# A change to a kernel

A Trainium2 kernel in Tile. Each change is traced through the code before it is run; then its result is given, and at the end why.

## The inputs

From the reference program:

~~~python
D_MODEL = 1024
BATCH = 1
SEQ = 512
DEPTH = 1
MIX_WIDTH = 512
FOX_HEAD_DIM = 64
FOX_HEADS = MIX_WIDTH // FOX_HEAD_DIM
FOX_BLOCK = 128
HGRN_KEY_DIM = 64
HGRN_HEADS = MIX_WIDTH // HGRN_KEY_DIM
HGRN_VAL_DIM = MIX_WIDTH // HGRN_HEADS
HGRN_CHUNK = 64
RWKV_HEAD_DIM = 64
RWKV_HEADS = MIX_WIDTH // RWKV_HEAD_DIM
RWKV_DECAY_RANK = 64
RWKV_ICLR_RANK = 64
RWKV_VRES_RANK = 32
RWKV_GATE_RANK = 128
RWKV_LN_EPS = 64e-5
N_BRANCH = 3
D_FF = 2816
CONV_WIDTH = 3
NORM_EPS = 1e-6
MASK_VALUE = -1e30
LOG_FLOOR = 1e-30
FOX_SIZES = (MIX_WIDTH, MIX_WIDTH, MIX_WIDTH, FOX_HEADS)
HGRN_SIZES = (MIX_WIDTH, MIX_WIDTH, MIX_WIDTH, MIX_WIDTH)
RWKV_SIZES = (MIX_WIDTH, MIX_WIDTH, MIX_WIDTH, RWKV_DECAY_RANK, RWKV_ICLR_RANK, RWKV_GATE_RANK)
GATE_SIZES = (D_MODEL, D_MODEL, D_MODEL)
GROUP_SIZES = (sum(FOX_SIZES), sum(HGRN_SIZES), sum(RWKV_SIZES), sum(GATE_SIZES))
N_IN = sum(GROUP_SIZES)
kernel_name = 'hybrid_fox_hgrn2_rwkv7_block'
_first_inputs = setup_inputs
~~~

The reference program's inputs, by name, type and shape:

~~~text
x: float32 [1, 512, 1024]
c: float32 [1, 1024]
w_ada: float32 [1, 1024, 6144]
b_ada: float32 [1, 6144]
norm1_g: float32 [1, 1024]
norm2_g: float32 [1, 1024]
w_in: float32 [1, 1024, 8456]
fox_b_f: float32 [1, 8]
fox_q_gain: float32 [1, 64]
fox_k_gain: float32 [1, 64]
hgrn_lb: float32 [1, 512]
hgrn_o_gain: float32 [1, 64]
rwkv_mu: float32 [1, 1792]
rwkv_w0: float32 [1, 512]
rwkv_w2: float32 [1, 64, 512]
rwkv_a0: float32 [1, 512]
rwkv_a2: float32 [1, 64, 512]
rwkv_g2: float32 [1, 128, 512]
rwkv_k_k: float32 [1, 512]
rwkv_k_a: float32 [1, 512]
rwkv_r_k: float32 [1, 8, 64]
rwkv_ln_w: float32 [1, 512]
rwkv_ln_b: float32 [1, 512]
rwkv_vres_down: float32 [0, 1024, 32]
rwkv_vres_mu: float32 [0, 32]
rwkv_v0: float32 [0, 512]
rwkv_v2: float32 [0, 32, 512]
w_branch: float32 [1, 3, 512, 1024]
w_out: float32 [1, 1024, 1024]
w_up: float32 [1, 1024, 5632]
conv_w: float32 [1, 3, 5632]
conv_b: float32 [1, 5632]
w_down: float32 [1, 2816, 1024]
~~~

## The kernel

This version passes the check below. Parts that the changes do not touch are left out, as marked.

~~~python
import math
from contextlib import ExitStack
import concourse.bass as bass
import concourse.tile as tile
from concourse import mybir
from concourse._compat import with_exitstack
F32 = mybir.dt.float32
F32R = mybir.dt.float32r
I32 = mybir.dt.int32
AF = mybir.ActivationFunctionType
ALU = mybir.AluOpType
AX = mybir.AxisListType
PSUM = bass.MemoryType.PSUM
DRAM = bass.MemoryType.DRAM
D, S, W, DFF = 1024, 512, 512, 2816
FOX0, HG0, RW0, GA0 = 0, 1544, 3592, 5384
EXPM = math.exp(-0.5)
CONST_COLS = [("ident", 128), ("gmask0", 128), ("gmask1", 128), ("bones", 128),
              ("hind32", 32), ("half16", 2), ("half32", 2), ("id64", 64), ("sel8", 8), ("i16", 256), ("causal", 512)]
CONST_OFF, _o = {}, 0
for _n, _w in CONST_COLS:
    CONST_OFF[_n] = (_o, _o + _w)
    _o += _w
NCONST = _o
LEVELS = (1, 2, 4, 8, 16, 32)
ROWS = [("b_ada", 48), ("norm1_g", 8), ("norm2_g", 8), ("rwkv_mu", 14), ("rwkv_w0", 4), ("rwkv_a0", 4),
        ("rwkv_k_k", 4), ("rwkv_k_a", 4), ("rwkv_r_k", 4), ("rwkv_ln_w", 4), ("rwkv_ln_b", 4),
        ("hgrn_lb", 4), ("fox_q_gain", 1), ("fox_k_gain", 1), ("hgrn_o_gain", 1), ("fox_b_f", 1)]
ROW_OFF, _o = {}, 0
for _n, _w in ROWS:
    ROW_OFF[_n] = _o
    _o += _w
NROWS = _o
NFIRST = 56
@with_exitstack
def block_kernel(ctx: ExitStack, tc: tile.TileContext, I, out, dbg=None, upto=99):
    nc = tc.nc
    sync, v, s, g, pe = nc.sync, nc.vector, nc.scalar, nc.gpsimd, nc.tensor
    P = 128
    cp = ctx.enter_context(tc.tile_pool(name="c", bufs=1))
    hp = ctx.enter_context(tc.tile_pool(name="h", bufs=1))
    wp = ctx.enter_context(tc.tile_pool(name="w", bufs=3))
    bp = ctx.enter_context(tc.tile_pool(name="b", bufs=1))
    dp = ctx.enter_context(tc.tile_pool(name="d", bufs=1, space=DRAM))
    psm = ctx.enter_context(tc.tile_pool(name="psm", bufs=3, space=PSUM))
    psb = ctx.enter_context(tc.tile_pool(name="psb", bufs=5, space=PSUM))
    NP2 = 66
    WB = (3, 6, 6)
    LO_POOL = 3
    ET = mybir.EngineType
    MAN = None
    LAT = (0.7, 2.0)
    MORDER = (1, 0, 2)
    cnt = [0]
    def nm(n):
        cnt[0] += 1
        return f"{n}_{cnt[0]}"
    def T2(n, shape=(P, 512), dt=F32):
        return bp.tile(list(shape), dt, tag="p2", bufs=NP2, name=nm(n))
    def small(n, shape, bufs=2):
        return bp.tile(list(shape), F32, tag="sm_" + n, bufs=bufs, name=nm(n))
    clk = [0.0]
    def mm(o, lhsT, rhs, start=True, stop=True):
        n = rhs.free_size() if hasattr(rhs, "free_size") else math.prod(rhs.shape[1:])
        if rhs.dtype == F32R:
            clk[0] += n / 2400
        else:
            half = (0.5 if lhsT.shape[0] <= 64 else 1.0) * (0.25 if math.prod(lhsT.shape[1:]) <= 32 else 1.0)
            clk[0] += half * max(0.17, n / 600)
        return pe.matmul(o, lhsT=lhsT, rhs=rhs, start=start, stop=stop)
    def transpose(o, i, idn):
        clk[0] += 0.11 if i.shape[0] > 64 else 0.07
        pe.transpose(o, i, idn)
    avail = {}
    def need(*keys):
        for k in keys:
            while k not in avail:
                yield None
        t = max(avail[k][0] for k in keys) - clk[0]
        if t > 0:
            yield t
        return [avail[k][1] for k in keys]
    def post(key, val, lat=0.0):
        avail[key] = (clk[0] + lat, val)
    def run(streams):
        live = [[gen, 0.0, False] for gen in streams]
        while live:
            done = False
            for st in live:
                if st[1] > clk[0] + 1e-9:
                    continue
                c0, n0 = clk[0], len(avail)
                try:
                    lat = next(st[0])
                except StopIteration:
                    live.remove(st)
                    done = True
                    break
                if lat is None and c0 == clk[0] and n0 == len(avail):
                    continue
                lat = lat or 0.0
                st[1] = clk[0] + (lat * LAT[0] + LAT[1] if lat else 0.0)
                done = True
                break
            if not done:
# ... lines 106 to 108 left out
    def PSM():
        return psm.tile([P, 512], F32, tag="mm", name=nm("mm"))
    def PSB():
        return psb.tile([P, 512], F32, tag="br", name=nm("br"))
    def dump(name, ap_sb, ap_dram):
        if dbg is not None and name in dbg:
            sync.dma_start(ap_dram(dbg[name]), ap_sb)
    def bc(ap, axis, shape):
        return ap.unsqueeze(axis).broadcast_to(list(shape))
    def as3(t, b):
        return t.rearrange("p (a b) -> p a b", b=b)
    ET = mybir.EngineType
    if MAN:
        ctx.enter_context(tc.manual_schedule(engines=MAN))
    con = cp.tile([P, NCONST], F32, name="con")
    lmask = cp.tile([P, 6, 64], I32, name="lmask")
    last = {}
    def behind(key, emit):
        if key in last:
            with tc.issue_after(last[key]):
                r = emit()
        else:
            r = emit()
        last[key] = r.ins
        return r
    def first_dma(o, i):
        behind("dma", lambda: sync.dma_start(o, i))
    crow = cp.tile([8, P], F32, name="crow")
    first_dma(crow, I["c"].rearrange("l (a b) -> (l a) b", b=P))
    first_dma(con[:, 0:P], I["consts"][:, 0:P])
    def K(n):
        a, b = CONST_OFF[n]
        return con[:, a:b]
    ident = K("ident")
    neghalf = cp.tile([P, 64], F32, name="neghalf")
    g.memset(neghalf, -0.5)
    ones = cp.tile([P, P], F32, name="ones")
    g.memset(ones, 1.0)
    cols = cp.tile([P, NROWS], F32, name="cols")
    def C(n, j=0, k=1):
        o = ROW_OFF[n] + j
        return cols[:, o:o + k]
    def load_rows(names, first):
        q = first_dma if first else g.dma_start
        rows = T2("rows", [P, P])
        if not first:
            g.memset(rows, 0.0)
        base = 0 if first else NFIRST
        for n, w in names:
            o = ROW_OFF[n] - base
            src = I[n]
            if n == "fox_b_f":
                q(rows[o:o + 1, 0:8], src)
            elif w == 1:
                for hh in range(2):
                    q(rows[o:o + 1, hh * 64:hh * 64 + 64], src)
            else:
                src = src.rearrange("l (a b) -> (l a) b", b=128) if n != "rwkv_r_k" else src.rearrange(
                    "l (a e) d -> (l a) (e d)", e=2)
                q(rows[o:o + w, :], src)
        return rows
    def put_rows(rows, first):
        a, b = (0, NFIRST) if first else (NFIRST, NROWS)
        ps = PSB()
        pe.transpose(ps[:, 0:b - a], rows[0:b - a, :], ident[0:b - a, 0:b - a])
        v.tensor_copy(cols[:, a:b], ps[:, 0:b - a])
    modc = cp.tile([P, 48], F32, name="modc")
    def ada_load(j, start=False):
        raws = []
        for k in range(8):
            raw = T2("ada")
            (first_dma if start else sync.dma_start)(raw, I["w_ada"][0, k * P:(k + 1) * P, j * 512:(j + 1) * 512])
            raws.append(raw)
        return raws
    rows1 = load_rows(ROWS[2:], False)
    ada_raw = {2: ada_load(2, True)}
    rows0 = load_rows(ROWS[:2], True)
    ada_raw[0] = ada_load(0, True)
    xt = [[T2("x") for _ in range(2)] for _ in range(4)]
    for tt in range(4):
        for hf in range(2):
            first_dma(xt[tt][hf], I["x"][0, tt * P:(tt + 1) * P, hf * 512:(hf + 1) * 512])
    ada_raw[3] = ada_load(3, True)
    w_in = I["w_in"][0]
    first_tiles = [RW0 + 12 * P, RW0 + 4 * P, RW0]
    fraw = []
    for c0 in first_tiles:
        raw = wp.tile([P, 4, P], F32, tag="raw", bufs=WB[0], name=nm("raw"))
        first_dma(raw, w_in[0:512, c0:c0 + P].rearrange("(k p) n -> p k n", p=P))
        fraw.append(raw)
    ada_raw[1] = ada_load(1, True)
    for i, c0 in enumerate(first_tiles):
        raw = wp.tile([P, 4, P], F32, tag="raw", bufs=WB[0], name=nm("raw"))
        first_dma(raw, w_in[512:1024, c0:c0 + P].rearrange("(k p) n -> p k n", p=P))
        fraw.append(raw)
    first_dma(con[:, P:], I["consts"][:, P:])
    first_dma(lmask, I["masks"].rearrange("p (a b) -> p a b", b=64))
    ps0 = PSB()
    pe.transpose(ps0[:, 0:8], crow, ident[0:8, 0:8])
    ccol = small("ccol", [P, 8], 1)
    v.tensor_copy(ccol, ps0[:, 0:8])
    cs = small("cs", [P, 8], 1)
    s.activation(cs, ccol, AF.Sigmoid)
    v.tensor_tensor(out=cs, in0=cs, in1=ccol, op=ALU.mult)
    cb = cp.tile([P, 8, 32], F32, name="cb")
    v.tensor_copy(cb, bc(cs, 2, [P, 8, 32]))
    sel = cp.tile([P, 1], F32, name="sel")
    v.tensor_reduce(out=sel, in_=ident.rearrange("p (a b) -> p a b", b=32)[:, :, 0], axis=AX.X, op=ALU.add)
    def ada_put(j, ps):
        v.tensor_tensor(out=modc[:, 4 * j:4 * j + 4], in0=ps[:, 0:4], in1=C("b_ada", 4 * j, 4), op=ALU.add)
    def ada_first(j):
        ps = PSM()
        for k in range(8):
            q = k % 4
            mm(ps[32 * q:32 * q + 32, :], cb[:, k, :], ada_raw[j][k], k < 4, k >= 4)
        part = T2("adap")
        s.activation(part, ps, AF.Copy)
        ps = PSM()
        for q in range(4):
            last["ada"] = mm(ps[:, q:q + 1], part[:, q * P:(q + 1) * P], sel).ins
        ada_put(j, ps)
    def rstd_of(ss, n, eps, dst, w):
        g.tensor_scalar(out=dst, in0=ss, scalar1=1.0 / n, scalar2=eps, op0=ALU.mult, op1=ALU.add)
        g.tensor_tensor(out=dst, in0=dst, in1=neghalf[:, :w], op=ALU.pow)
    hhi = hp.tile([P, 8, 512], F32R, tag="hhi", name="hhi")
    hlo = hp.tile([P, 8, 512], F32R, tag="hlo", name="hlo")
    def normed(xs):
        ss = small("ss", [P, 2], 4)
        for hf in range(2):
            junk = T2("junk")
            last["sq"] = s.activation(junk, xs[hf], AF.Square, accum_out=ss[:, hf:hf + 1]).ins
        v.tensor_tensor(out=ss[:, 0:1], in0=ss[:, 0:1], in1=ss[:, 1:2], op=ALU.add)
        r = small("r", [P, 1], 4)
        rstd_of(ss[:, 0:1], D, 1e-6, r, 1)
        pair = []
        for hf in range(2):
            t = T2("xn")
            last["xn"] = v.tensor_scalar_mul(t, xs[hf], r).ins
            pair.append(t)
        return pair
    def modulation(sc, gname, sc_j, ks):
        v.scalar_tensor_tensor(out=sc[:, ks], in0=modc[:, sc_j + ks.start:sc_j + ks.stop], scalar=1.0,
                               in1=C(gname, ks.start, ks.stop - ks.start), op0=ALU.add, op1=ALU.mult)
    def turned(xn, tts, k):
        ps = PSB()
        for i, tt in enumerate(tts):
            pe.transpose(ps[:, i * P:(i + 1) * P], xn[tt][k // 4][:, (k % 4) * P:(k % 4 + 1) * P], ident)
        return ps
    def modulated(ps, tts, k, sc, sh_j, hi, lo):
        n = len(tts) * P
        tsl = slice(tts[0] * P, tts[0] * P + n)
        hf32 = T2("hf")
        last["mod"] = s.activation(hf32[:, :n], ps[:, :n], AF.Identity, bias=modc[:, sh_j + k:sh_j + k + 1], scale=sc[:, k:k + 1]).ins
        last["hi"] = v.tensor_copy(hi[:, k, tsl], hf32[:, :n]).ins
        v.tensor_tensor(out=lo[:, k, tsl], in0=hf32[:, :n], in1=hi[:, k, tsl].bitcast(F32), op=ALU.subtract)
    nld = [0]
    def split(raw, shape, leng):
        hi = wp.tile(list(shape), F32R, tag="whi", bufs=WB[1], name=nm("whi"))
        lo = wp.tile(list(shape), F32R, tag="wlo", bufs=WB[2], name=nm("wlo"))
        s.activation(hi, raw, AF.Copy)
        (g if leng == "g" else v).tensor_tensor(out=lo, in0=raw, in1=hi.bitcast(F32), op=ALU.subtract)
        return hi, lo
    def load(src, r0, nr, c0, ncol):
        nld[0] += 1
        sh = [P, nr // P, ncol]
        raw = wp.tile(sh, F32, tag="raw", bufs=WB[0], name=nm("raw"))
        sync.dma_start(raw, src[r0:r0 + nr, c0:c0 + ncol].rearrange("(k p) n -> p k n", p=P))
        return split(raw, sh, "g" if nld[0] % LO_POOL == 0 else "v")
    def load4(src, c0, hf):
        hi, lo = load(src, hf * 512, 512, c0, P)
        return [(hi[:, k, :], lo[:, k, :]) for k in range(4)]
    def load8(src, c0):
        return load4(src, c0, 0) + load4(src, c0, 1)
    def mm3(ps, lh, ll, rh, rl, first, last):
        mm(ps, lh, rh, first, False)
        mm(ps, lh, rl, False, False)
        mm(ps, ll, rh, False, last)
    ALLT = list(range(4))
    put_rows(rows0, True)
    ada_first(2)
    ada_first(0)
    xn = [normed(xt[tt]) for tt in range(4)]
    tps = [turned(xn, ALLT, k) for k in range(4)]
    sc1 = small("sc1", [P, 8], 1)
    modulation(sc1, "norm1_g", 8, slice(0, 4))
    for k in range(4):
        modulated(tps[k], ALLT, k, sc1, 0, hhi, hlo)
    fw = []
    for i, raw in enumerate(fraw[:3]):
        with tc.issue_after(last["sq"]), tc.issue_after(last["hi" if i else "xn"]):
            hi, lo = split(raw, [P, 4, P], "v")
        fw.append([(hi[:, k, :], lo[:, k, :]) for k in range(4)])
    fps = []
    ada_first(3)
    tps = [turned(xn, ALLT, k) for k in range(4, 8)]
    ada_first(1)
    modulation(sc1, "norm1_g", 8, slice(4, 8))
    for k in range(4, 8):
        modulated(tps[k - 4], ALLT, k, sc1, 0, hhi, hlo)
    for i in range(3):
        fps.append(PSM())
        for k in range(4):
            mm3(fps[i], fw[i][k][0], fw[i][k][1], hhi[:, k, :], hlo[:, k, :], k == 0, False)
        with tc.issue_after(last["hi"]), tc.issue_after(last["mod"]):
            hi, lo = split(fraw[3 + i], [P, 4, P], "v")
        fw[i] += [(hi[:, k, :], lo[:, k, :]) for k in range(4)]
    with tc.issue_after(last["ada"]):
        put_rows(rows1, False)
    for k in range(8):
        dump("h", hhi[:, k, :].bitcast(F32), lambda d: d[k * P:(k + 1) * P, :])
    HS = [slice(0, 64), slice(64, 128)]
    def chunk_tokens(src, dst):
        ps = PSB()
        for tt in range(4):
            transpose(ps[:, tt * P:(tt + 1) * P], src[:, tt * P:(tt + 1) * P], ident)
        for par in range(2):
            pv = ps[HS[par]].rearrange("p (c e b) -> p c e b", e=2, b=64)
            for hh in range(2):
                for d in dst:
                    s.activation(d(hh, par), pv[:, :, hh, :], AF.Copy)
    def chunk_channels(src):
        ps = PSB()
        for i in range(4):
            transpose(ps[:, i * P:(i + 1) * P], src[:, 2 * i:2 * i + 2, :].rearrange("p a b -> p (a b)"), ident)
        pv = ps.rearrange("p (i e t) -> p i e t", e=2, t=64)
        return [(hh, par, pv[HS[par], :, hh, :]) for hh in range(2) for par in range(2)]
    def by_par(t, hh, par):
        return t[HS[hh]].rearrange("p (i two t) -> p i two t", two=2, t=64)[:, :, par, :]
    def head_rstd(pss, n, eps, dst):
        v.tensor_scalar(out=dst, in0=pss, scalar1=1.0 / n, scalar2=eps, op0=ALU.mult, op1=ALU.add)
        g.tensor_tensor(out=dst, in0=dst, in1=neghalf[:, :dst.shape[-1]], op=ALU.pow)
    def head_spread(rn):
        rnx = T2("rnx")
        v.tensor_copy(as3(rnx, 64), bc(rn, 2, [P, 8, 64]))
        return rnx
    def head_bcast(rnx):
        psr = PSB()
        for tt in range(4):
            transpose(psr[:, tt * P:(tt + 1) * P], rnx[:, tt * P:(tt + 1) * P], ident)
        return psr
    def head_sums(sqs, sums=None):
        n = len(sqs) * P
        ps = PSB()
        for i, sq in enumerate(sqs):
            for q in range(4):
                mm(ps[32 * q:32 * q + 32, i * P:(i + 1) * P], ones[:, 0:32] if sums else K("hind32"), sq[:, q * P:(q + 1) * P])
        t = T2("hs")
        v.tensor_copy(t[:, :n], ps[:, :n])
        yield 0.6
        ps = PSB()
# ... lines 359 to 365 left out
    omlb = small("omlb", [P, 4])
    v.tensor_tensor(out=lbm, in0=C("hgrn_lb", 0, 4), in1=C("hgrn_lb", 0, 4), op=ALU.subtract)
    s.activation(lbe, lbm, AF.Exp)
    v.reciprocal(lbr, lbe)
    v.tensor_tensor(out=lbr, in0=lbr, in1=lbe, op=ALU.mult)
    v.tensor_tensor(out=lb, in0=lbr, in1=lbr, op=ALU.subtract)
    v.tensor_scalar(out=omlb, in0=lb, scalar1=-1.0, scalar2=1.0, op0=ALU.mult, op1=ALU.add)
    def split_y(y):
        hi, lo = T2("yhi", dt=F32R), T2("ylo", dt=F32R)
        s.activation(hi, y, AF.Copy)
        g.tensor_tensor(out=lo, in0=y, in1=hi.bitcast(F32), op=ALU.subtract)
        return hi, lo
    def hgrn(gi):
        sig, q = yield from need(("hf", gi), ("hq", gi))
        gate = T2("gate")
        v.tensor_scalar(out=gate, in0=sig, scalar1=omlb[:, gi:gi + 1], scalar2=lb[:, gi:gi + 1],
# ... lines 382 to 399 left out
        fa = T2("fta")
        for li, m in enumerate(LEVELS):
            ps = PSB()
            for c in range(8):
# ... lines 404 to 417 left out
        V = T2("V", [P, 8, 64])
# ... lines 419 to 423 left out
        ps = PSB()
# ... lines 425 to 433 left out
        ps = PSB()
        for c in range(8):
            for hh in range(2):
                o = ps[HS[hh], c * 64:(c + 1) * 64]
                if c > 0:
                    mm(o, qf[HS[hh], c * 64:(c + 1) * 64], mt[HS[hh], c, :], True, False)
                mm(o, a[HS[hh], c, :], V[HS[hh], c, :], c == 0, True)
        osq = T2("osq")
        s.activation(osq, ps, AF.Square)
# ... lines 443 to 447 left out
        on = T2("on", [P, 8, 64])
# ... lines 449 to 457 left out
    def hgrn_evac(n, gi, ps):
        if n == "hf":
            t = T2("sig")
            s.activation(t, ps, AF.Sigmoid)
        elif n == "hi":
            t = T2("vi")
            s.activation(t, ps, AF.Copy)
        else:
            t, sg = T2(n), T2("sg")
# ... lines 467 to 472 left out
    ncum = dp.tile([2, 8, 512], F32, name="ncum")
# ... lines 474 to 476 left out
    g.memset(wf, 0.0)
    s.dma_start(wf[:, :, 0:8], w_in[:, 1536:1544].rearrange("(k p) n -> p k n", p=P))
    def fox_decay():
        ps = PSB()
        for ip, part in enumerate((hhi, hlo)):
            for k in range(8):
                q = k % 4
                mm(ps[32 * q:32 * q + 32, :], wf[:, k, :], part[:, k, :].bitcast(F32), ip == 0 and k < 4,
                   ip == 1 and k >= 4)
        fp = T2("fp")
        s.activation(fp, ps, AF.Copy)
        yield 1.0
        ps = PSB()
# ... lines 490 to 497 left out
        yield 2.0
        v.scalar_tensor_tensor(out=z, in0=z, scalar=0.0, in1=nz, op0=ALU.min, op1=ALU.subtract)
        one = T2("one", [8, 512])
        g.memset(one, 1.0)
# ... lines 502 to 507 left out
    def fox_evac(n, gi, ps):
        raw = T2(n)
        s.activation(raw, ps, AF.Copy)
        post((n, gi), raw, 1.0)
    def fox(gi):
        rn = small("qkr", [P, 2, 4, 2])
# ... lines 514 to 522 left out
        QK = []
# ... lines 524 to 541 left out
        ps = PSB()
        for tt in range(4):
            transpose(ps[:, tt * P:(tt + 1) * P], vc[:, tt * P:(tt + 1) * P], ident)
        V = T2("fv")
        s.activation(V, ps, AF.Copy)
        yield 1.5
        y = T2("yf")
        for tt in range(4):
            n = (tt + 1) * P
            PTs, Ls = [], []
            for hh in range(2):
                QT, KT = QK[hh], QK[2 + hh]
                ps = PSB()
                mm(ps[:, :n], QT[:, tt * P:(tt + 1) * P], KT[:, :n])
                L = T2("L")
# ... lines 557 to 574 left out
            for hh in range(2):
# ... lines 576 to 578 left out
                PT = T2("PT")
                if hh:
                    s.activation(PT[:, :n], pt[:, :n], AF.Copy)
                else:
                    v.tensor_copy(PT[:, :n], pt[:, :n])
# ... lines 584 to 586 left out
            for st in range(tt + 1):
                for hh in range(2):
                    mm(psy[HS[hh], 0:P], V[:, st * P + hh * 64:st * P + hh * 64 + 64], PTs[hh][:, st * P:(st + 1) * P],
                       st == 0, st == tt)
            s.activation(y[:, tt * P:n], psy[:, 0:P], AF.Copy)
            yield 0.0
        yield 0.5
# ... lines 594 to 596 left out
    for n in ("rwkv_w2", "rwkv_a2"):
        raw, hi, lo = T2("w2", [64, 512]), T2("w2h", dt=F32R), T2("w2l", [64, 512], F32R)
        sync.dma_start(raw, I[n][0])
        for hh in range(2):
            s.activation(hi[HS[hh]], raw, AF.Copy)
# ... lines 602 to 605 left out
    ones64 = cp.tile([P, 64], F32, name="ones64")
# ... lines 607 to 611 left out
    def rwkv_evac(n, j, ps):
        t = T2(n)
        s.activation(t, ps, AF.Identity, scale=omu[:, j:j + 1], bias=0.0)
        v.scalar_tensor_tensor(out=t[:, 1:], in0=ps[:, :511], scalar=C("rwkv_mu", j), in1=t[:, 1:],
                               op0=ALU.mult, op1=ALU.add)
        lat = 1.8
        if n == "rwa":
            s.activation(t[0:64, :], t[0:64, :], AF.Tanh)
            lat = 2.5
        if n == "rg":
            s.activation(t, t, AF.Sigmoid)
            lat = 2.5
        if n == "rwa":
            ll = []
            for hh in range(2):
                st = T2("lst", dt=F32R)
                s.activation(st[0:64], t[HS[hh]], AF.Copy)
                tz = t[0:64]
                if hh:
                    tz = T2("tz", [64, 512])
                    v.tensor_copy(tz, t[64:128])
                v.tensor_tensor(out=st[64:128], in0=tz, in1=st[0:64].bitcast(F32), op=ALU.subtract)
                ll.append(st)
            t, lat = ll, 5.0
        post((n, j % 4 if j < 12 else 0), t, lat)
    def f2(ap):
        return ap.rearrange("p a b -> p (a b)")
    def dview(t, off, dims):
        flat = t if len(t.shape) == 1 else t.rearrange("a b -> (a b)")
        base = flat[0:1]
        return bass.AP(base.tensor, base.offset + off, dims)
    def rwkv_a(gi):
# ... lines 644 to 647 left out
        def lowrank(ps, i):
            mm(ps, w2s[i][0][:, gs], L1[i], True, False)
            mm(ps, w2s[i][1][:, gs], L1[i][0:64, :], False, True)
# ... lines 651 to 658 left out
        sq = T2("ksq")
        s.activation(sq, kx, AF.Square, scale=C("rwkv_k_k", gi))
# ... lines 661 to 689 left out
        AR, BK = [], []
        for hf in range(2):
# ... lines 692 to 702 left out
        rk = T2("rk")
        v.scalar_tensor_tensor(out=rk, in0=rx, scalar=C("rwkv_r_k", gi), in1=kx, op0=ALU.mult, op1=ALU.mult)
        yield 3.0
        G, BT = [[None, None], [None, None]], []
        Ld = T2("Ld", [P, 8, 64])
        for hf in range(2):
            for hh in range(2):
                hs = HS[hh]
                ps = PSB()
                for cl in range(4):
                    mm(ps[:, cl * P:(cl + 1) * P], f2(BK[hf][hs, cl]), f2(AR[hf][hs, cl]))
                G[hh][hf] = T2("G", [P, 4, 128])
                s.activation(Ld[hs, hf * 4:hf * 4 + 4, :], as3(ps, 128)[hs, :, 0:64], AF.Copy)
                v.tensor_tensor(out=G[hh][hf], in0=as3(ps, 128), in1=bc(K(f"gmask{hh}"), 1, [P, 4, P]), op=ALU.mult)
                yield 0.0
        d1 = dp.tile([8 * 8320], F32, tag="d1", bufs=2, name=nm("d1"))
# ... lines 719 to 723 left out
        XZ = T2("XZ", [64, 2, 16, 16])
        X = XZ[:, 0, :, :]
        g.tensor_copy(X.rearrange("p i j -> p (i j)"), K("i16")[0:64, :])
        yield 1.0
        psk = PSB()
        mm(psk, K("bones"), rk)
        bv = T2("bv")
        v.tensor_tensor(out=bv, in0=psk, in1=vx, op=ALU.mult)
        yield 0.0
        for hh in range(2):
# ... lines 734 to 737 left out
            bt = T2("BT", [P, 8, 64])
            s.activation(bt, as3(ps, 64), AF.Copy)
            BT.append(bt)
            yield 0.0
        yield 4.0
        for st in range(15):
            n, w = 15 - st, st + 1
            v.tensor_tensor(out=tmp[:, 0:n, 0:w], in0=bc(lam[:, st, st + 1:], 2, [64, n, w]),
                            in1=bc(X[:, st, 0:w], 1, [64, n, w]), op=ALU.mult)
            v.tensor_tensor(out=X[:, st + 1:, 0:w], in0=X[:, st + 1:, 0:w], in1=tmp[:, 0:n, 0:w], op=ALU.subtract)
            yield 0.5
        g.tensor_copy(XZ[:, 1, :, :], X.rearrange("p i j -> p j i"))
        d2 = dp.tile([2, 8 * 2048], F32, tag="d2", bufs=2, name=nm("d2"))
# ... lines 751 to 754 left out
        UV = [T2("UV", [P, 4, 2, 64]) for _ in range(2)]
        MV = [T2("MV", [P, 4, 2, 64]) for _ in range(2)]
# ... lines 757 to 759 left out
        Q = [slice(32 * q, 32 * q + 32) for q in range(4)]
# ... lines 761 to 765 left out
        ps = PSB()
# ... lines 767 to 769 left out
        Y16 = T2("Y16", [P, 8, 32])
        s.activation(Y16, ps[:, 0:256].rearrange("p (c j) -> p c j", j=32), AF.Copy)
        yield 0.6
        ps = PSB()
# ... lines 774 to 778 left out
        XZ32 = T2("XZ32", [P, 2, 8, 32])
        v.tensor_tensor(out=XZ32, in0=XZ16, in1=ps.rearrange("p (x c j) -> p x c j", x=2, j=32), op=ALU.subtract)
        yield 0.8
        Z64 = T2("Z64", [P, 8, 64])
        v.tensor_tensor(out=Z64.rearrange("p c (b j) -> p c b j", b=2), in0=bc(XZ32[:, 1], 2, [P, 8, 2, 32]),
                        in1=K("half32").unsqueeze(1).unsqueeze(3).broadcast_to([P, 8, 2, 32]), op=ALU.mult)
        ps = PSB()
# ... lines 786 to 789 left out
        for hh in range(2):
            s.activation(Y32[Q[2 * hh + 1]], ps[Q[2 * hh + 1], 0:256].rearrange("p (c j) -> p c j", j=32), AF.Copy)
        yield 0.8
        ps = PSB()
# ... lines 794 to 796 left out
        for hh in range(2):
            v.tensor_scalar(out=Z64[Q[2 * hh], :, 32:64], in0=ps[Q[2 * hh], 0:256].rearrange("p (c j) -> p c j", j=32),
                            scalar1=-1.0, scalar2=0.0, op0=ALU.mult, op1=ALU.add)
            for hf in range(2):
                s.activation(G[hh][hf][HS[hh], :, 0:64], AR[hf][HS[hh], :, 0, :], AF.Copy)
        post(("A", gi), (G, BT, AR, UV, MV, Z64, wc, bv), 1.2)
        yield 0.0
    def rwkv_b(gi):
# ... lines 805 to 808 left out
        for c in range(8):
            hf, cl = c // 4, c % 4
            uv, mv = UV[c % 2][:, c // 2], MV[c % 2][:, c // 2]
            ps = PSB()
            for hh in range(2):
                ho = HS[1 - hh]
                if c > 0:
                    mm(ps[HS[hh], 0:64], G[hh][hf][:, cl, 0:64], mv[:, hh, :])
                else:
                    mm(ps[HS[hh], 0:64], G[hh][hf][ho, cl, 0:64], uv[ho, hh, :])
            xs = xst[:, cl, 0, :]
            v.tensor_copy(xs, ps[:, 0:64])
            if 0 < c < 7:
                for hh in range(2):
# ... lines 823 to 825 left out
            for hh in range(2):
                mm(ps[HS[hh], 64:128], Z64[HS[hh], c, :], xs[HS[hh], :])
            for hh in range(2):
                v.tensor_scalar(out=uv[HS[hh], hh, :], in0=ps[HS[hh], 64:128], scalar1=-1.0, scalar2=0.0,
# ... lines 830 to 843 left out
            for hh in range(2):
                hs = HS[hh]
                o = ps[hs, 192:256]
                if c > 0:
                    mm(o, AR[hf][hs, cl, 1, :], mv[hs, hh, :], True, False)
                mm(o, G[hh][hf][:, cl, 64:128], uv[:, hh, :], c == 0, True)
            s.activation(ot[:, c, :], ps[:, 192:256], AF.Copy)
            yield 0.3
        post(("chained", gi), None)
        sm = small("gsum", [P, 8])
        v.tensor_reduce(out=sm, in_=ot, axis=AX.X, op=ALU.add, negate=True)
        v.tensor_scalar(out=sm, in0=sm, scalar1=1.0 / 64, scalar2=0.0, op0=ALU.mult, op1=ALU.add)
        xc = T2("gxc", [P, 8, 64])
        v.tensor_tensor(out=xc, in0=ot, in1=bc(sm, 2, [P, 8, 64]), op=ALU.add)
        yield 2.0
        sq = T2("gsq", [P, 8, 64])
        s.activation(sq, xc, AF.Square)
        yield 0.7
        vr = small("gvar", [P, 8])
        v.tensor_reduce(out=vr, in_=sq, axis=AX.X, op=ALU.add)
        head_rstd(vr, 64, 64e-5, vr)
        yield 1.5
# ... lines 866 to 881 left out
    mg = []
    def proj(c0, evac, *arg, after=None):
        def compute(w):
            ps = PSM()
            for k in range(8):
                mm3(ps, w[k][0], w[k][1], hhi[:, k, :], hlo[:, k, :], k == 0, k == 7)
                yield 0.0
            evac(*arg, ps)
        return lambda: load8(w_in, c0), compute, after
    def gate_evac(key, ps):
        t = T2("gt")
        s.activation(t, ps, AF.Sigmoid)
        post(key, t)
    def ysplit(i):
        def compute(_):
            for k in range(4):
                y, = yield from need(("y", i, k))
                hi, lo = T2("yhi", dt=F32R), T2("ylo", dt=F32R)
                s.activation(hi, y, AF.Copy)
                (g if k % 2 else v).tensor_tensor(out=lo, in0=y, in1=hi.bitcast(F32), op=ALU.subtract)
                post(("ys", i, k), (hi, lo))
        return lambda: None, compute, [("y", i, k) for k in range(4)]
    mhl, wo = [], []
    wo_raw = []
    def wo_load(k):
        def compute(_):
            for q in range(2):
                wo_raw.append(T2("wo"))
                sync.dma_start(wo_raw[-1], I["w_out"][0, k * P:(k + 1) * P, q * 512:(q + 1) * 512])
            yield 0.0
        return lambda: None, compute, [("gate", MORDER[2], k)]
    def wo_split(k):
        def compute(_):
            for q in range(2):
                raw = wo_raw[2 * k + q]
                hi, lo = T2("wohi", dt=F32R), T2("wolo", dt=F32R)
                s.activation(hi, raw, AF.Copy)
                (g if q else v).tensor_tensor(out=lo, in0=raw, in1=hi.bitcast(F32), op=ALU.subtract)
                wo.append((hi, lo))
            yield 0.0
        return lambda: None, compute, [("gate", MORDER[2], 7)]
    def merge(i, mt, first, final):
        def compute(w):
            whi, wlo = w
            y = []
            for k in range(4):
                y += yield from need(("ys", i, k))
            ps = PSM()
            for k in range(4):
                mm3(ps, whi[:, k, :], wlo[:, k, :], y[k][0], y[k][1], k == 0, k == 3)
                yield 0.0
            gt, = yield from need(("gate", i, mt))
            if first:
                mg.append(T2("mg"))
                v.tensor_tensor(out=mg[mt], in0=ps, in1=gt, op=ALU.mult)
            else:
                v.tensor_tensor(out=gt, in0=ps, in1=gt, op=ALU.mult)
                (v if final else g).tensor_tensor(out=mg[mt], in0=mg[mt], in1=gt, op=ALU.add)
            if final:
                hi, lo = T2("mhi", dt=F32R), T2("mlo", dt=F32R)
                s.activation(hi, mg[mt], AF.Copy)
                v.tensor_tensor(out=lo, in0=mg[mt], in1=hi.bitcast(F32), op=ALU.subtract)
                mhl.append((hi, lo))
        return lambda: load(I["w_branch"][0, i], 0, 512, mt * P, P), compute, [("y", i, k) for k in range(4)] + [("gate", i, mt)]
    def ada_stream():
        yield 60.0
        for j in (6, 7, 8, 9, 4, 5, 10, 11):
            raws = ada_load(j)
            acc = T2("adac")
            yield 3.0
            for k in range(8):
                if k == 0:
                    v.tensor_scalar(out=acc, in0=raws[k], scalar1=cs[:, 0:1], scalar2=0.0, op0=ALU.mult, op1=ALU.add)
                else:
                    v.scalar_tensor_tensor(out=acc, in0=raws[k], scalar=cs[:, k:k + 1], in1=acc, op0=ALU.mult, op1=ALU.add)
                yield 3.0
            if 6 <= j < 10:
                pss = yield from head_sums([acc], "ones32")
                v.tensor_tensor(out=modc[:, 4 * j:4 * j + 4], in0=pss[:, 0, :, 0], in1=C("b_ada", 4 * j, 4), op=ALU.add)
            else:
                bb = T2("bb")
                sync.dma_start(bb, I["b_ada"][0:1, j * 512:(j + 1) * 512].partition_broadcast(P)[:, 0, :])
                ps = PSB()
                mm(ps, ones, acc)
                dst = (gt1 if j < 6 else gt2)[j % 2]
                v.tensor_tensor(out=dst, in0=ps, in1=bb, op=ALU.add)
            yield 3.0
    def big(jobs):
        def pick():
            for i, job in enumerate(jobs):
                if all(k in avail for k in job[2]):
                    del jobs[i]
                    return job, job[0]()
            return None
        nxt = None
        while jobs or nxt:
            if nxt is None:
                nxt = pick()
            if nxt is None:
                yield None
                continue
            cur, nxt = nxt, pick()
            yield from cur[0][1](cur[1])
            yield 0.0
    def proj_rest(i, n, j):
        def compute(_):
            for k in range(4):
                w = fw[i][4 + k]
                mm3(fps[i], w[0], w[1], hhi[:, 4 + k, :], hlo[:, 4 + k, :], False, k == 3)
                yield 0.0
            rwkv_evac(n, j, fps[i])
        return lambda: None, compute, []
    jobs = [proj_rest(0, "rwa", 12), proj_rest(1, "rk", 4), proj_rest(2, "rr", 0)]
    for gi in range(4):
        def gate(n):
            return [(n, gi - 1)] if gi else []
        for n, j in (("rk", 4 + gi), ("rr", gi), ("rv", 8 + gi))[0 if gi else 2:]:
            jobs.append(proj(RW0 + j * P, rwkv_evac, n, j, after=gate("rwkv_a")))
        for n, o in (("hf", 512), ("hq", 0), ("hi", 1024), ("hg", 1536)):
            jobs.append(proj(HG0 + o + gi * P, hgrn_evac, n, gi, after=gate("hgrn")))
        if gi == 0:
            jobs.append(proj(RW0 + 13 * P, rwkv_evac, "rg", 13, after=[]))
        for n, o in (("fq", 0), ("fk", 512), ("fv", 1024)):
            jobs.append(proj(FOX0 + o + gi * P, fox_evac, n, gi, after=gate("fox")))
    first, late = True, [("fox", 3)]
    for i in MORDER:
        jobs.append(ysplit(i))
        for mt in range(8):
            jobs.append(proj(GA0 + i * D + mt * P, gate_evac, ("gate", i, mt), after=late))
            if i == MORDER[2]:
                jobs.append(wo_load(mt))
        late = late + [("y", i, k) for k in range(4)]
        for mt in range(8):
            if i == MORDER[2]:
                jobs.append(wo_split(mt))
            jobs.append(merge(i, mt, first, i == MORDER[2]))
        first = False
    def each(f):
        for gi in range(4):
            post((f.__name__, gi), None)
            yield from f(gi)
    def foxes():
        yield from fox_decay()
        yield from each(fox)
    run([each(rwkv_b), each(rwkv_a), each(hgrn), foxes(), ada_stream(), big(jobs)])
    for k in range(8):
        dump("mg", mg[k], lambda d: d[k * P:(k + 1) * P, :])
    x1 = [mg[2 * tt:2 * tt + 2] for tt in range(4)]
    for tt in range(4):
        for hf in range(2):
            sync.dma_start(x1[tt][hf], I["x"][0, tt * P:(tt + 1) * P, hf * 512:(hf + 1) * 512])
    h2 = [hp.tile([P, 8, 512], F32R, tag=n, name="h2" + n) for n in ("hhi", "hlo")]
    sc2 = small("sc2", [P, 8], 1)
    modulation(sc2, "norm2_g", 32, slice(0, 8))
    xn = [None] * 4
    def out_mm(ps, tt, q, k):
        tsl = slice(tt * P, (tt + 1) * P)
        mm3(ps, mhl[k][0][:, tsl], mhl[k][1][:, tsl], wo[2 * k + q][0], wo[2 * k + q][1], k == 0, k == 7)
    def out_evac(ps, tt, q):
        t = T2("t1")
        v.tensor_tensor(out=t, in0=ps, in1=gt1[q], op=ALU.mult)
        xs = x1[tt][q]
        (v if tt == 3 else g).tensor_tensor(out=xs, in0=xs, in1=t, op=ALU.add)
        if q == 1:
            xn[tt] = normed(x1[tt])
    def norm_half(i):
        tts = [2 * i, 2 * i + 1]
        for k in range(8):
            ps = turned(xn, tts, k)
            hf32 = T2("hf")
            tsl = slice(i * 256, i * 256 + 256)
            s.activation(hf32[:, 0:256], ps[:, 0:256], AF.Identity, bias=modc[:, 24 + k:25 + k], scale=sc2[:, k:k + 1])
            v.tensor_copy(h2[0][:, k, tsl], hf32[:, 0:256])
            (g if k % 2 else v).tensor_tensor(out=h2[1][:, k, tsl], in0=hf32[:, 0:256], in1=h2[0][:, k, tsl].bitcast(F32),
                                              op=ALU.subtract)
    tiles = [(tt, q) for tt in range(4) for q in range(2)]
    pss = [PSM() for _ in range(3)]
    for k in range(8):
        for ps, (tt, q) in zip(pss, tiles):
            out_mm(ps, tt, q, k)
    for ps, (tt, q) in zip(pss, tiles):
        out_evac(ps, tt, q)
    for i, (tt, q) in enumerate(tiles[3:]):
        ps = PSM()
        for k in range(8):
            out_mm(ps, tt, q, k)
# ... lines 1068 to 1070 left out
    for tt in range(4):
# ... lines 1072 to 1076 left out
    cw = cp.tile([P, 4, 44], F32, name="cw")
    ps = PSB()
# ... lines 1079 to 1082 left out
    def up_mm(w, ps, tsl):
        for k in range(8):
            mm3(ps[:, tsl], w[k][0], w[k][1], h2[0][:, k, tsl], h2[1][:, k, tsl], k == 0, k == 7)
    begun = []
    for jj in (0, 22, 1):
        begun.append((load8(w_up, jj * P), PSM()))
        up_mm(*begun[-1], slice(0, 256))
    norm_half(1)
    for b in begun:
        up_mm(*b, slice(256, 512))
    ACT = []
    for j in range(22):
        us = []
        for part in range(2):
# ... lines 1097 to 1099 left out
            else:
                w = load8(w_up, jj * P)
                ps = PSM()
                up_mm(w, ps, slice(0, 512))
            u = T2("u")
# ... lines 1105 to 1112 left out
        ahi, alo = T2("ahi", dt=F32R), T2("alo", dt=F32R)
        s.activation(ahi, us[0], AF.Copy)
        v.tensor_tensor(out=alo, in0=us[0], in1=ahi.bitcast(F32), op=ALU.subtract)
        ACT.append((ahi, alo))
    acc = [PSM() for _ in range(3)] + [PSB() for _ in range(5)]
    w_down = I["w_down"][0]
    KT = 19
    def down_mm(k, q, tt, w):
        tsl = slice(tt * P, (tt + 1) * P)
        mm3(acc[tt * 2 + q], ACT[k][0][:, tsl], ACT[k][1][:, tsl], w[0][:, 0, :], w[1][:, 0, :], k == 0, k == 21)
    for k in range(KT):
        for q in range(2):
# ... lines 1125 to 1129 left out
        for tt in range(4):
# ... lines 1131 to 1158 left out
    for mm in LEVELS:
        masks.append((s_ // (2 * mm) == t_ // (2 * mm)) & (t_ % (2 * mm) >= mm) & (s_ % (2 * mm) < mm))
    return np.ascontiguousarray(con), np.ascontiguousarray(np.concatenate(masks, axis=1).astype(np.int32))
_INS = ['x', 'c', 'w_ada', 'b_ada', 'norm1_g', 'norm2_g', 'w_in', 'fox_b_f', 'fox_q_gain', 'fox_k_gain',
# ... lines 1163 to 1165 left out
def kernel(**inputs):
    import numpy as _np
    import concourse.bacc as _bacc
    import concourse.tile as _tile
    from concourse import mybir as _mybir
    from concourse.bass_utils import run_bass_kernel_spmd as _run
    nc = _bacc.Bacc("TRN2", target_bir_lowering=False, num_devices=1)
    arrays, aps = {}, {}
    feeds = {n: _np.ascontiguousarray(inputs[n]) for n in _INS}
    feeds["consts"], feeds["masks"] = _constants(_np)
    for name, a in feeds.items():
        arrays[f"in_{name}_dram"] = a
        aps[name] = nc.dram_tensor(f"in_{name}_dram", a.shape, _mybir.dt.from_np(a.dtype), kind="ExternalInput").ap()
    out = nc.dram_tensor("out_0_dram", (1, S, D), F32, kind="ExternalOutput").ap()
    with _tile.TileContext(nc) as tc:
        block_kernel(tc, aps, out)
    r = _run(nc, [arrays], core_ids=[0])
    return r.results[0]["out_0_dram"]
~~~

## The check

Each version is built for the chip and then run in the instruction-level simulator with its race detector on. The run must end, and the outputs must be finite and agree with the reference within bounds. A version can fail by a data race, a semaphore race, a deadlock, NaN or inf, wrong values, a read of memory that it has not written, or a refusal by the build. The simulator fills memory that was never written with NaN and refuses most reads of bytes that still belong to an earlier tile. Tile gives a tile its slot at its first write; tiles of one tag take their slots in the order in which the code first writes them, while other ready work may be reordered; a deadlock over slots is found when the kernel is built.

## Change 1, to the kernel above

~~~diff
--- before.py
+++ after.py
@@ -46,6 +46,9 @@
     psb = ctx.enter_context(tc.tile_pool(name="psb", bufs=5, space=PSUM))
     NP2 = 66
     WB = (3, 6, 6)
+    NF = 3
+    NT = 3
+    FIRST = [RW0 + 12 * P, RW0 + 4 * P, RW0, RW0 + 8 * P]
     LO_POOL = 3
     ET = mybir.EngineType
     MAN = None
@@ -183,24 +186,22 @@
     rows1 = load_rows(ROWS[2:], False)
     ada_raw = {2: ada_load(2, True)}
     rows0 = load_rows(ROWS[:2], True)
-    ada_raw[0] = ada_load(0, True)
     xt = [[T2("x") for _ in range(2)] for _ in range(4)]
     for tt in range(4):
         for hf in range(2):
             first_dma(xt[tt][hf], I["x"][0, tt * P:(tt + 1) * P, hf * 512:(hf + 1) * 512])
-    ada_raw[3] = ada_load(3, True)
+    ada_raw[0] = ada_load(0, True)
     w_in = I["w_in"][0]
-    first_tiles = [RW0 + 12 * P, RW0 + 4 * P, RW0]
+    first_tiles = FIRST[:NF]
     fraw = []
-    for c0 in first_tiles:
-        raw = wp.tile([P, 4, P], F32, tag="raw", bufs=WB[0], name=nm("raw"))
-        first_dma(raw, w_in[0:512, c0:c0 + P].rearrange("(k p) n -> p k n", p=P))
-        fraw.append(raw)
-    ada_raw[1] = ada_load(1, True)
-    for i, c0 in enumerate(first_tiles):
-        raw = wp.tile([P, 4, P], F32, tag="raw", bufs=WB[0], name=nm("raw"))
-        first_dma(raw, w_in[512:1024, c0:c0 + P].rearrange("(k p) n -> p k n", p=P))
-        fraw.append(raw)
+    for hf in range(2):
+        for c0 in first_tiles:
+            raw = T2("fraw", [P, 4, P])
+            first_dma(raw, w_in[hf * 512:hf * 512 + 512, c0:c0 + P].rearrange("(k p) n -> p k n", p=P))
+            fraw.append(raw)
+        if hf == 0:
+            ada_raw[3] = ada_load(3, True)
+            ada_raw[1] = ada_load(1, True)
     first_dma(con[:, P:], I["consts"][:, P:])
     first_dma(lmask, I["masks"].rearrange("p (a b) -> p a b", b=64))
     ps0 = PSB()
@@ -217,13 +218,13 @@
     def ada_put(j, ps):
         v.tensor_tensor(out=modc[:, 4 * j:4 * j + 4], in0=ps[:, 0:4], in1=C("b_ada", 4 * j, 4), op=ALU.add)
     def ada_first(j):
-        ps = PSM()
+        ps = PSB()
         for k in range(8):
             q = k % 4
             mm(ps[32 * q:32 * q + 32, :], cb[:, k, :], ada_raw[j][k], k < 4, k >= 4)
         part = T2("adap")
         s.activation(part, ps, AF.Copy)
-        ps = PSM()
+        ps = PSB()
         for q in range(4):
             last["ada"] = mm(ps[:, q:q + 1], part[:, q * P:(q + 1) * P], sel).ins
         ada_put(j, ps)
@@ -232,7 +233,7 @@
         g.tensor_tensor(out=dst, in0=dst, in1=neghalf[:, :w], op=ALU.pow)
     hhi = hp.tile([P, 8, 512], F32R, tag="hhi", name="hhi")
     hlo = hp.tile([P, 8, 512], F32R, tag="hlo", name="hlo")
-    def normed(xs):
+    def norm_stats(xs):
         ss = small("ss", [P, 2], 4)
         for hf in range(2):
             junk = T2("junk")
@@ -240,12 +241,16 @@
         v.tensor_tensor(out=ss[:, 0:1], in0=ss[:, 0:1], in1=ss[:, 1:2], op=ALU.add)
         r = small("r", [P, 1], 4)
         rstd_of(ss[:, 0:1], D, 1e-6, r, 1)
+        return r
+    def norm_scale(xs, r):
         pair = []
         for hf in range(2):
             t = T2("xn")
             last["xn"] = v.tensor_scalar_mul(t, xs[hf], r).ins
             pair.append(t)
         return pair
+    def normed(xs):
+        return norm_scale(xs, norm_stats(xs))
     def modulation(sc, gname, sc_j, ks):
         v.scalar_tensor_tensor(out=sc[:, ks], in0=modc[:, sc_j + ks.start:sc_j + ks.stop], scalar=1.0,
                                in1=C(gname, ks.start, ks.stop - ks.start), op0=ALU.add, op1=ALU.mult)
@@ -286,32 +291,43 @@
     ALLT = list(range(4))
     put_rows(rows0, True)
     ada_first(2)
-    ada_first(0)
-    xn = [normed(xt[tt]) for tt in range(4)]
-    tps = [turned(xn, ALLT, k) for k in range(4)]
     sc1 = small("sc1", [P, 8], 1)
     modulation(sc1, "norm1_g", 8, slice(0, 4))
+    xn, rs = [], [norm_stats(xt[0])]
+    for tt in range(4):
+        if tt < 3:
+            rs.append(norm_stats(xt[tt + 1]))
+        xn.append(norm_scale(xt[tt], rs[tt]))
+    tps = [turned(xn, ALLT, k) for k in range(4)]
+    ada_first(0)
+    def fsplit(i):
+        hi, lo = T2("fwh", [P, 4, P], F32R), T2("fwl", [P, 4, P], F32R)
+        s.activation(hi, fraw[i], AF.Copy)
+        (g if i % 2 else v).tensor_tensor(out=lo, in0=fraw[i], in1=hi.bitcast(F32), op=ALU.subtract)
+        return [(hi[:, k, :], lo[:, k, :]) for k in range(4)]
+    def fmm(i, k):
+        mm3(fps[i], fw[i][k][0], fw[i][k][1], hhi[:, k, :], hlo[:, k, :], k == 0, k == 7)
+    fw = [fsplit(i) for i in range(NF)]
+    fps = [PSM() for i in range(3)] + [PSB() for i in range(3, NF)]
     for k in range(4):
         modulated(tps[k], ALLT, k, sc1, 0, hhi, hlo)
-    fw = []
-    for i, raw in enumerate(fraw[:3]):
-        with tc.issue_after(last["sq"]), tc.issue_after(last["hi" if i else "xn"]):
-            hi, lo = split(raw, [P, 4, P], "v")
-        fw.append([(hi[:, k, :], lo[:, k, :]) for k in range(4)])
-    fps = []
+        for i in range(2):
+            fmm(i, k)
+    for i in range(2, 3):
+        for k in range(4):
+            fmm(i, k)
     ada_first(3)
-    tps = [turned(xn, ALLT, k) for k in range(4, 8)]
+    tps = [turned(xn, ALLT, k) for k in range(4, 4 + NT)]
+    for i in range(3, NF):
+        for k in range(4):
+            fmm(i, k)
     ada_first(1)
+    tps += [turned(xn, ALLT, k) for k in range(4 + NT, 8)]
     modulation(sc1, "norm1_g", 8, slice(4, 8))
     for k in range(4, 8):
         modulated(tps[k - 4], ALLT, k, sc1, 0, hhi, hlo)
-    for i in range(3):
-        fps.append(PSM())
-        for k in range(4):
-            mm3(fps[i], fw[i][k][0], fw[i][k][1], hhi[:, k, :], hlo[:, k, :], k == 0, False)
-        with tc.issue_after(last["hi"]), tc.issue_after(last["mod"]):
-            hi, lo = split(fraw[3 + i], [P, 4, P], "v")
-        fw[i] += [(hi[:, k, :], lo[:, k, :]) for k in range(4)]
+    for i in range(NF):
+        fw[i] += fsplit(NF + i)
     with tc.issue_after(last["ada"]):
         put_rows(rows1, False)
     for k in range(8):
@@ -985,17 +1001,16 @@
             yield 0.0
     def proj_rest(i, n, j):
         def compute(_):
-            for k in range(4):
-                w = fw[i][4 + k]
-                mm3(fps[i], w[0], w[1], hhi[:, 4 + k, :], hlo[:, 4 + k, :], False, k == 3)
+            for k in range(4, 8):
+                fmm(i, k)
                 yield 0.0
             rwkv_evac(n, j, fps[i])
         return lambda: None, compute, []
-    jobs = [proj_rest(0, "rwa", 12), proj_rest(1, "rk", 4), proj_rest(2, "rr", 0)]
+    jobs = [proj_rest(i, n, j) for i, (n, j) in enumerate((("rwa", 12), ("rk", 4), ("rr", 0), ("rv", 8))[:NF])]
     for gi in range(4):
         def gate(n):
             return [(n, gi - 1)] if gi else []
-        for n, j in (("rk", 4 + gi), ("rr", gi), ("rv", 8 + gi))[0 if gi else 2:]:
+        for n, j in (("rk", 4 + gi), ("rr", gi), ("rv", 8 + gi))[0 if gi else NF - 1:]:
             jobs.append(proj(RW0 + j * P, rwkv_evac, n, j, after=gate("rwkv_a")))
         for n, o in (("hf", 512), ("hq", 0), ("hi", 1024), ("hg", 1536)):
             jobs.append(proj(HG0 + o + gi * P, hgrn_evac, n, gi, after=gate("hgrn")))
~~~

### Trace

1. The diff, hunk by hunk.
   - Constants: `NF = 3`, `NT = 3`, and `FIRST` with four column offsets.
   - Loads: `ada_raw[0]` moves behind the x loads, and `fraw` moves from `wp` tag "raw" to `T2` (tag "p2", 66 slots). `ada_load(3)` and `ada_load(1)` now stand between the two `hf` halves.
   - `ada_first`: two `PSM()` become two `PSB()` (psm 3 banks, psb 5 banks).
   - `normed` is split into `norm_stats` and `norm_scale`, with `small` tags "ss" and "r" (4 bufs each).
   - Head: statistics run one tile ahead, `ada_first(0)` comes after `turned`, and `fsplit` and `fmm` are new. `fps` is allocated earlier, the matmuls are interleaved with `modulated`, and several `issue_after` blocks are gone.
   - `proj_rest` uses `fmm`, and the job list is built from `NF`.

2. Names. `P = 128` stands above the new constants and `RW0` is global, so `FIRST` evaluates. `FIRST[:3]` gives RW0+1536, RW0+512, RW0, the old `first_tiles`. With `NF - 1` = 2, the slice `[0 if gi else NF - 1:]` equals the old one, and the job tuple cut to `[:NF]` is rwa, rk, rr. `fmm` reads `fw` and `fps` only when called, and both are bound before the first call. `range(3, NF)` is empty both times.

3. fraw indices. For hf=0 the list gets entries 0, 1, 2 (rows 0 to 511); for hf=1 entries 3, 4, 5 (rows 512 to 1023). `fw[i] += fsplit(NF + i)` takes `fraw[3+i]`, the second half of the same columns. `fw[i][0..3]` therefore pairs with `hhi` k=0..3 and `fw[i][4..7]` with k=4..7. The old `fw[i][4 + k]` with `hhi[:, 4 + k, :]` for k 0..3 is `fmm(i, k)` for k 4..7. Indices agree.

4. Accumulation flags. `fmm` passes `k == 0, k == 7`. For fps[0] the sequence is k=0 first matmul start, 22 middle ones, and k=7 third matmul stop. The bank is shared with nobody: each `PSM()` tile is one whole 2 KiB bank, and all three psm slots are now the `fps`. Could the interleaving of fps[0] and fps[1] lose partial sums? The Trainium skill's PSUM page says a `first_mm` clears bits only in its own bank and written quadrants, so groups in two banks do not disturb each other. No other start touches those banks before the proj_rest jobs finish.

5. psm slots. Could an earlier `PSM()` now wait behind `fps`? `ada_first` no longer uses psm, so fps[0..2] are its first three tiles. The next `PSM()` is in `proj`, whose job follows the three `proj_rest` jobs in `big`. That tile needs fps[0], released after `rwkv_evac(n, j, fps[i])` of job 0, which is emitted earlier. No cycle.

6. psb slots, by hand. `ps0`, the `put_rows` tile and two for `ada_first(2)` are each consumed by a copy or an add next to them. `turned` k=0..3 then holds 4 banks. `ada_first(0)` takes the fifth for its first ps; `s.activation(part, ps, AF.Copy)` frees it, and the second ps can take it. Is the second one written while the first is live? No: it reads `part`, which exists only after that copy. `ada_put` frees the second. `modulated(tps[k])` for k=0..3 then frees the four. `ada_first(3)` needs one or two; `turned` k=4..6 holds 3; `ada_first(1)` has 2 banks left; `turned` k=7 makes 4 held. `put_rows(rows1)` takes the fifth or a freed one. The frees by `modulated` 4..7 need modc from `ada_first(3)` and `ada_first(1)`, both earlier in order than that loop and each with a bank left for its tiles.

7. modc columns. `ada_put(j)` writes 4j..4j+3. `modulation(sc1, "norm1_g", 8, slice(0, 4))` reads modc 8..11, written by j=2, which runs just before. `modulated` k=0..3 reads the bias modc 0..3 from j=0; `ada_first(0)` precedes that loop. Slice 4..8 reads modc 12..15 (j=3), and bias 4..7 comes from j=1; both precede. `C("b_ada")` and `C("norm1_g")` lie in columns 0..55 from `put_rows(rows0, True)`, since 48 + 8 = 56 = `NFIRST`. No read precedes its write.

8. p2 slots in the head. First writes: rows1 1, ada2 8, rows0 1, x 8, ada0 8, fraw 3, ada3 8, ada1 8, fraw 3 = 48, so no load waits for a slot. adap of j=2 makes 49, junk and xn 16 give 65, and adap of j=0 66. The next six, fwh and fwl, need releases. Available ones are the ada2 tiles (8, last read in `ada_first(2)`), rows0, the junk tiles, and x after its scale. All those readers stand earlier in the code and depend on none of the fw tiles. hf for k=0..3 and the later adap follow, with ada0 and fraw[0..2] freed too. xn (8), fw (12) and ada3/ada1 (16), with the remaining fraw, stay below 66. No slot cycle.

9. p2 in `run`. Six of the twelve fw tiles, those of `fsplit(NF + i)`, now live in p2 until the three `proj_rest` jobs. Do they collide with the later peak? These are the first jobs in `big`, with empty `after`; their PE time is 3 × 4 × 3 × 512/2400, about 7.7 in `clk`. `ada_stream` opens with `yield 60.0`, which adds 44 to its start. The hgrn and rwkv streams stop in `need` for evacuations not yet posted. Only fox_decay and the w2 setup are active beside them; their left-out parts are not guessed at, but the printed pieces are a handful of tiles. `clk` before `run` sums the same matmuls (same counts of `mm` and no extra), so the emission order in `run` stays as it was, apart from rounding. The fw tiles are dead by the time the streams fill the pool.

10. `fsplit` operands. `hi` is written as F32R by ACT, and `lo` by Vector or Pool from SBUF `fraw` and `hi.bitcast(F32)`; none is PSUM, which matters for i=1, 3, 5 on Pool. All are [128, 4, 128], 2 KiB per partition. Slices `hi[:, k, :]` are [128, 128], written fully before `fmm`.

11. Statistics order. `rs` starts with tile 0, each trip appends tt+1 for tt<3, and `norm_scale(xt[tt], rs[tt])` uses the matching one. At tt=3 no append happens and rs[3] exists from tt=2. At most two r tiles are awaiting use against 4 buffers. `normed` still returns the pair for `out_evac`.

12. Removed `issue_after` blocks. They were only order hints on ACT and Vector; the data edges (raw to hi, hi to lo, lo to matmul) are tracked by tile accesses. `last["ada"]` is still set by `ada_first(1)` before `put_rows(rows1, False)`, a PE edge to an earlier matmul. `last["xn"]` is still set, and no remaining printed line needs it. The hhi writes for k=4..7 touch slices that the running `fmm` k<4 does not read.

13. Weighing. The riskiest new access is the psb tile of `ada_first(0)` with four `tps` banks held; it closes through `s.activation(part, ps, AF.Copy)`, which frees the one bank in turn. The second risk is fw occupying p2, closed by the first three jobs. No fault was found; the forecast is that the version passes, with left-out slot demand in `run` as the residual doubt.

Verdict before the run: it passes the check (chance of passing: 91 in 100).

### Result

The version passed the check.

## Why change 1 passed

A near version deadlocked:

~~~text
DeadlockException: Deadlock detected!
Tile whi_191_742 (needed by I-744, InstActivation from kernel.py::272) is waiting for a slot of tag 'whi' of pool 'w' (bufs=6); all of that tag's slots are held by whi_153_588, whi_156_594, whi_160_617, whi_163_623, whi_180_687, whi_183_693.
Tile raw_207_803 (needed by I-804, InstDMACopy from kernel.py::279) is waiting for a slot of tag 'raw' of pool 'w' (bufs=3); all of that tag's slots are held by raw_190_740, raw_193_746, raw_204_797.
Tile mm_101_393 (needed by I-394, InstMatmult from kernel.py::72) is waiting for a slot of tag 'mm' of pool 'psm' (bufs=3); all of that tag's slots are held by mm_94_338, mm_95_339, mm_96_340.
[cut]
~~~

From that version to this one:

~~~diff
--- before.py
+++ after.py
@@ -48,4 +48,5 @@
     WB = (3, 6, 6)
     NF = 3
+    NT = 3
     FIRST = [RW0 + 12 * P, RW0 + 4 * P, RW0, RW0 + 8 * P]
     LO_POOL = 3
@@ -218,5 +219,5 @@
         v.tensor_tensor(out=modc[:, 4 * j:4 * j + 4], in0=ps[:, 0:4], in1=C("b_ada", 4 * j, 4), op=ALU.add)
     def ada_first(j):
-        ps = PSM()
+        ps = PSB()
         for k in range(8):
             q = k % 4
@@ -224,5 +225,5 @@
         part = T2("adap")
         s.activation(part, ps, AF.Copy)
-        ps = PSM()
+        ps = PSB()
         for q in range(4):
             last["ada"] = mm(ps[:, q:q + 1], part[:, q * P:(q + 1) * P], sel).ins
@@ -317,9 +318,10 @@
             fmm(i, k)
     ada_first(3)
-    tps = [turned(xn, ALLT, k) for k in range(4, 8)]
+    tps = [turned(xn, ALLT, k) for k in range(4, 4 + NT)]
     for i in range(3, NF):
         for k in range(4):
             fmm(i, k)
     ada_first(1)
+    tps += [turned(xn, ALLT, k) for k in range(4 + NT, 8)]
     modulation(sc1, "norm1_g", 8, slice(4, 8))
     for k in range(4, 8):
~~~

The danger is the early first writes of the `fps` tiles, by `fmm(i, 0)` ahead of `ada_first(3)`: the three `fps` tiles take all three slots of tag `mm`. They are released only after `rwkv_evac` in `proj_rest`, whose `fmm(i, k)` for k 4 to 7 reads `hhi` slices. Those slices come from the second `modulated` loop, which needs `modc` columns written by `ada_first(3)` and `ada_first(1)`.

In the near version `ada_first` began with `ps = PSM()`, so `ada_first(3)` asked for a fourth `mm` slot and closed the cycle. The message shows this: `mm_101_393`, needed by a matmul, waits on `mm_94_338`, `mm_95_339` and `mm_96_340`. The name counter agrees: after 94 to 96 for `fps`, four `hf` tiles take 97 to 100, so 101 is the first tile of `ada_first(3)`. The `whi` and `raw` waits are likely downstream, since the loaded weights cannot be used.

With both lines `ps = PSB()`, `ada_first` draws on the five `br` slots: at most four `turned` tiles are held beside it, and its own tiles are freed in turn by `s.activation(part, ps, AF.Copy)` and by the add in `ada_put`. The rule comes from the code's `bufs` and the message: when all of a tag's slots are held, at least one slot's release must not depend on the tile waiting for a slot. The build refused the near version, so it was never run. Whether the `NT` split alone matters is not run.

On a chip. No chip run of this version is shown, and a pass in the simulator leaves that open.

The trace in hindsight. Step 5 decided it: "`ada_first` no longer uses psm, so fps[0..2] are its first three tiles", the two lines in `ada_first` that, beside the `NT` split, separate this version from the deadlocked one; step 6 then closed the cost on `psb` and step 7 the `modc` dependence. Recounted: 48 head tiles before compute, 66 with the second `adap`; 36 matmuls give 7.68; 60 × 0.7 + 2 = 44. Step 13 ranked `ada_first(0)` as riskiest, where the near version's failure was at `ada_first(3)`. Step 9 rested on left-out lines of `fox_decay` and of the streams; the pass settles that doubt about `p2`, since a deadlock over slots would have been found at the build.

To carry over. When long-lived accumulators are first written earlier and fill every slot of a PSUM tag, check that no tile of that tag is still to be written on the path that produces the accumulators' remaining operands.
